# A change to a kernel

A Trainium2 kernel in raw Bass. Each change is traced through the code before it is run; then its result is given, and at the end why.

## The inputs

From the reference program:

~~~python
D_MODEL = 1024
BATCH = 1
SEQ = 2048
DEPTH = 1
DEC_BATCH = 1
DEC_SEQ = 32
PAST_LEN = 1024
CHUNK = 64
D_MIX = D_MODEL
C_CONV = D_MIX // 2
N_HEADS = 8
HEAD_DIM = (D_MIX - C_CONV) // N_HEADS
D_ATTN = N_HEADS * HEAD_DIM
D_IN = 2 * C_CONV + 3 * D_ATTN
CONV_W = 31
Q_BLOCK = 128
N_GROUPS = 4
EXPERTS_PER_GROUP = 8
N_EXPERTS = N_GROUPS * EXPERTS_PER_GROUP
TOP_K = 2
D_EXPERT = D_MODEL // 2
ROW_BLOCK = 128
EPS = 1e-6
kernel_name = "hymba_conformer_stickbreak_hmoe_stream"
_drawn_inputs = setup_inputs
def setup_inputs(seed: int = 0) -> dict:
    key = jax.random.key(seed)
    ks = jax.random.split(key, 24)
    f32 = jnp.float32
    nrm = lambda k, shape, s: jax.random.normal(k, shape, f32) * s
    L = DEPTH
    return {
        "x_prompt": nrm(ks[0], (BATCH, SEQ, D_MODEL), 1.0),
        "x_sample": nrm(ks[1], (DEC_BATCH, DEC_SEQ, D_MODEL), 1.0),
        "cache_k": nrm(ks[2], (L, DEC_BATCH, PAST_LEN, N_HEADS, HEAD_DIM), 1.0),
        "cache_v": nrm(ks[3], (L, DEC_BATCH, PAST_LEN, N_HEADS, HEAD_DIM), 1.0),
        "cache_conv": nrm(ks[4], (L, DEC_BATCH, CONV_W - 1, C_CONV), 0.5),
        "norm_mix_g": 1.0 + nrm(ks[5], (L, D_MODEL), 0.02),
        "w_in": nrm(ks[6], (L, D_MODEL, D_IN), D_MODEL ** -0.5),
        "conv_w": nrm(ks[7], (L, CONV_W, C_CONV), CONV_W ** -0.5),
        "conv_b": nrm(ks[8], (L, C_CONV), 0.02),
        "conv_ln_g": 1.0 + nrm(ks[9], (L, C_CONV), 0.02),
        "conv_ln_b": nrm(ks[10], (L, C_CONV), 0.02),
        "q_norm_g": 1.0 + nrm(ks[11], (L, HEAD_DIM), 0.02),
        "k_norm_g": 1.0 + nrm(ks[12], (L, HEAD_DIM), 0.02),
        "attn_out_g": 1.0 + nrm(ks[13], (L, N_HEADS, HEAD_DIM), 0.02),
        "w_out": nrm(ks[14], (L, D_MIX, D_MODEL), D_MIX ** -0.5),
        "norm_ffn_g": 1.0 + nrm(ks[15], (L, D_MODEL), 0.02),
        "w_router_group": nrm(ks[16], (L, D_MODEL, N_GROUPS), D_MODEL ** -0.5),
        "w_router_expert": nrm(ks[17], (L, D_MODEL, N_EXPERTS), D_MODEL ** -0.5),
        "w_exp_gate": nrm(ks[18], (L, N_EXPERTS, D_MODEL, D_EXPERT), D_MODEL ** -0.5),
        "w_exp_up": nrm(ks[19], (L, N_EXPERTS, D_MODEL, D_EXPERT), D_MODEL ** -0.5),
        "w_exp_down": nrm(ks[20], (L, N_EXPERTS, D_EXPERT, D_MODEL), D_EXPERT ** -0.5),
    }
def setup_inputs(seed=0):
    import zlib
    import numpy as np
    out = dict(_drawn_inputs(seed))
    spreads = {}
    factors = {'conv_ln_g': 3.51,
     'q_norm_g': 12.837,
     'k_norm_g': 9.733,
     'conv_ln_b': 5.888,
     'attn_out_g': 4.981,
     'norm_ffn_g': 3.393}
    for name, (base, spread) in spreads.items():
        noise = np.random.default_rng([zlib.crc32(name.encode()), seed]).standard_normal(out[name].shape)
        drawn = base * np.exp(spread * noise) if base else spread * noise
        out[name] = __import__('jax').numpy.asarray(drawn.astype(out[name].dtype))
    for name, factor in factors.items():
        out[name] = (out[name] * factor).astype(out[name].dtype)
    return out
~~~

## The kernel

This version passes the check below. Parts that the changes do not touch are left out, as marked.

~~~python
from contextlib import ExitStack
import concourse.bass as bass
from concourse import mybir
F32 = mybir.dt.float32
F32R = mybir.dt.float32r
I32 = mybir.dt.int32
ALU = mybir.AluOpType
ACT = mybir.ActivationFunctionType
AX = mybir.AxisListType
P = 128
D = 1024
KT = D // P
# ... lines 13 to 17 left out
SEQ, DEC, PAST = 2048, 32, 1024
PT = SEQ // P
NT = PT + 1
# ... lines 21 to 40 left out
def phase_project(nc, io, scr):
    with ExitStack() as ctx:
# ... lines 43 to 47 left out
        def sem(name):
            sems.append(nc.alloc_semaphore("p1_" + name))
# ... lines 50 to 107 left out
        def _(sp):
# ... lines 109 to 138 left out
            def body(p, t, s):
# ... lines 140 to 142 left out
                elif not first(p, 1):
# ... lines 144 to 160 left out
        def _(pe):
            def transpose_x(t, after_conv):
# ... lines 163 to 165 left out
                elif not first(t, 1):
# ... lines 167 to 170 left out
            def project(t, b, i):
# ... lines 172 to 178 left out
                elif c < 2:
                    pe.wait_ge(u_done, t)
                elif c < 4:
# ... lines 182 to 206 left out
            def ln2(t, b):
# ... lines 208 to 210 left out
                elif b == 0:
# ... lines 212 to 215 left out
            def ut_transpose(p, t, b):
# ... lines 217 to 219 left out
                elif last_pair(p):
                    pe.wait_ge(hist_done, PT // 2 + 1)
                elif not first(p, 2):
                    pe.wait_ge(act_ln, t - 2)
                elif not first(p, 1):
# ... lines 225 to 268 left out
        def _(act):
# ... lines 270 to 363 left out
        def _(dve):
# ... lines 365 to 423 left out
            def body(p, t, s):
# ... lines 425 to 427 left out
                def tile(t, b, steps):
                    conv_before(steps[0], steps[1])
# ... lines 430 to 432 left out
                    conv_before(steps[1], steps[2])
                    mean_squares(t, 0)
                    conv_before(steps[2], steps[3])
                    normalise(t, 0)
                    mean_squares(t, 1)
                    conv_before(steps[3], steps[4])
# ... lines 439 to 450 left out
        def _(pool):
# ... lines 452 to 460 left out
                hold(pool, sq_done, t + 1, passed)
                if not first(t, 2):
                    hold(pool, v_done, t - 1, passed)
                    hold(pool, u_done, t - 1, passed)
                pool.tensor_scalar(rtmp, ss[:, b:b + 1], 1.0 / D, EPS, ALU.mult, ALU.add).then_inc(rstd_step, 1)
                hold(pool, rstd_step, 2 * t + 1, passed)
                pool.tensor_tensor(rstd[:, b:b + 1], rtmp, mhalf[:, 0:1], ALU.pow).then_inc(rstd_step, 1)
                hold(pool, rstd_step, 2 * t + 2, passed)
                pool.tensor_scalar(rs2[:, b:b + 1], rstd[:, b:b + 1], rstd[:, b:b + 1], 1.0 / HD,
                                   ALU.mult, ALU.mult).then_inc(rstd_done, 1)
            def head_rms(t, b, n, ms, r):
                hold(pool, ms_done, 2 * t + n + 1, passed)
                if not first(t, 1):
                    hold(pool, qk_done, 2 * t - 1 + n, passed)
                pool.tensor_scalar(rqt, ms, rs2[:, b:b + 1], EPS, ALU.mult, ALU.add).then_inc(r_step, 1)
                hold(pool, r_step, 4 * t + 2 * n + 1, passed)
                pool.tensor_tensor(r, rqt, mhalf[:, :], ALU.pow).then_inc(r_step, 1)
                hold(pool, r_step, 4 * t + 2 * n + 2, passed)
                pool.tensor_scalar(r, r, rstd[:, b:b + 1], None, ALU.mult).then_inc(r_done, 1)
                hold(pool, r_done, 2 * t + n + 1, passed)
            def ln_scale(p, n):
                hold(pool, ln_stat, 4 * p + 2 * n, passed)
                if not first(p, 1):
                    hold(pool, normed_done, 2 * p, passed)
                pool.tensor_scalar(lnr[:, 0:n], mv[:, 0:n, 1], EPS, None, ALU.add).then_inc(ln_step, 1)
                hold(pool, ln_step, 3 * p + 1, passed)
                pool.tensor_tensor(lnr[:, 0:n], lnr[:, 0:n], mhalf[:, 0:n], ALU.pow).then_inc(ln_step, 1)
                hold(pool, ln_step, 3 * p + 2, passed)
                pool.tensor_tensor(lnm[:, 0:n], mv[:, 0:n, 0], lnr[:, 0:n], ALU.mult).then_inc(ln_step, 1)
                hold(pool, ln_step, 3 * p + 3, passed)
                pool.tensor_scalar(lnm[:, 0:n], lnm[:, 0:n], -1.0, None, ALU.mult).then_inc(ln_rs, 1)
            def ln_swish(t, b):
                hold(pool, act_ln, t + b + 1, passed)
                pool.tensor_tensor(normed[:, b, :], normed[:, b, :], sig, ALU.mult).then_inc(swish_done, 1)
            def key_gain(t):
                hold(pool, qk_done, 2 * t + 2, passed)
                k_heads = k_sb[:, :].rearrange("p (h d) -> p h d", h=NH)
                pool.tensor_tensor(k_heads, k_heads, gk[:, :].unsqueeze(1).broadcast_to([P, NH, HD]),
                                   ALU.mult).then_inc(kg_done, 1)
            inverse_rms(0, 0)
            def body(p, t, s):
                if not first(p, 2):
                    ln_swish(t - 4, 0)
                if not last_pair(p):
                    inverse_rms(t + 1, 1)
                head_rms(t, 0, 0, msq, rq)
                if not first(p, 2):
                    ln_swish(t - 4, 1)
                head_rms(t, 0, 1, msk, rk)
                key_gain(t)
                if not last_pair(p):
                    inverse_rms(t + 2, 0)
                    head_rms(t + 1, 1, 0, msq, rq)
                    head_rms(t + 1, 1, 1, msk, rk)
                    key_gain(t + 1)
                if not first(p, 1):
                    ln_scale(p - 1, 2)
            pairs(pool, body)
            ln_swish(PT - 2, 0)
            ln_swish(PT - 2, 1)
            ln_scale(PT // 2, 1)
            ln_swish(PT, 0)
    return sems
NKT = PT + PAST // P + 1
HG = NH // 2
GC = HG * HD
MAXU = 8
SCALE = HD ** -0.5
def key_tiles(t):
# ... lines 530 to 535 stand in the diff
            half = n if n <= MAXU else n // 2
            parts = [(0, n, False)] if n <= MAXU else [(half, n, False), (0, half, True)]
            units = [(t, h, lo, hi, more) for h in range(HG) for lo, hi, more in parts]
        else:
            units = [None] * 4
        jobs = []
        if t + 1 < PT:
            jobs.append(("k", t + 1))
        if g == 1 and 0 <= t - 2 < NT:
# ... lines 545 to 561 stand in the diff
def phase_attend(nc, io, scr, g, logits):
    with ExitStack() as ctx:
        pre = f"p2{g}_"
        def sb(name, shape, dt=F32):
            return ctx.enter_context(nc.sbuf_tensor(pre + name, shape, dt))
        def ps(name, shape):
            return ctx.enter_context(nc.psum_tensor(pre + name, shape, F32))
        sems = []
        def sem(name):
            sems.append(nc.alloc_semaphore(pre + name))
            return sems[-1]
        NB = 4 - g
        NA = 4
        UW = MAXU * P
        kt_sb = sb("kt", [P, HG, NKT * P], F32R)
        v_sb = sb("v", [P, NKT, GC])
        wo_hi = sb("wo_hi", [P, CT, D], F32R)
        wo_lo = sb("wo_lo", [P, CT, D], F32R)
        q_hi = sb("q_hi", [P, 2, HG, P], F32R)
        q_lo = sb("q_lo", [P, 2, HG, P], F32R)
        keep = sb("keep", [P, NB, UW + 4])
        wgt = sb("wgt", [P, NB, UW])
        at = sb("at", [P, NA, 4 * P])
        kd = sb("kd", [P, 2, HG, 2, HD])
        qd = sb("qd", [P, 2, HG, 2, HD])
        m_hi = sb("m_hi", [P, 2, CT, P], F32R)
        m_lo = sb("m_lo", [P, 2, CT, P], F32R)
        o_raw = sb("o_raw", [P, 2, GC])
        o_sq = sb("o_sq", [P, GC])
        o_n = sb("o_n", [P, 4, GC])
        y = sb("y", [P, 3, D])
        ident = sb("ident", [P, P])
        identb = sb("identb", [P, P], mybir.dt.bfloat16)
        mask = sb("mask", [P, P], mybir.dt.bfloat16)
        gq = sb("gq", [P, 1])
        go = sb("go", [P, CT])
        st = sb("st", [P, 40])
        oms, orr, ort = st[:, 0:4], st[:, 4:8], st[:, 8:12]
        ss, rt, rstd = st[:, 12:13], st[:, 13:14], st[:, 14:15]
        mhalf = sb("mhalf", [P, 4])
        if g == 0:
            c_ld = sb("c_ld", [P, 2, CT, P])
        else:
            o_a = sb("o_a", [P, 2, GC])
            g2 = sb("g2", [P, D])
            h2 = sb("h2", [P, 2, D])
            h2t = sb("h2t", [P, KT, P])
            wr = sb("wr", [P, KT, NR])
        raw = [wgt[:, 0, :], wgt[:, 1, :], wgt[:, 2, :], keep[:, 0, 0:UW]]
        zp = ps("zp", [P, 2, UW])
        tp = ps("tp", [P, 2, 4 * P])
        op = ps("op", [P, 4 * P])
        mp = ps("mp", [P, 4 * P])
        ready, const_in, raw_in = sem("ready"), sem("const_in"), [sem(f"raw_in{i}") for i in range(CT)]
        wo_hi_done, wo_lo_done = sem("wo_hi_done"), sem("wo_lo_done")
        k_in, q_in = [sem("k_in0"), sem("k_in1")], [sem("q_in0"), sem("q_in1")]
        mp_full, mp_free = sem("mp_full"), sem("mp_free")
        k_hi_done, k_done, q_hi_done, q_done = sem("k_hi_done"), sem("k_done"), sem("q_hi_done"), sem("q_done")
        z_done, sig_done, edge_done, scan_done, a_done = (sem("z_done"), sem("sig_done"), sem("edge_done"),
                                                          sem("scan_done"), sem("a_done"))
        t_done, cp_dve, cp_act, av_done = sem("t_done"), sem("cp_dve"), sem("cp_act"), sem("av_done")
        o_out, o_sq_done, o_ms, o_step, o_done = (sem("o_out"), sem("o_sq_done"), sem("o_ms"), sem("o_step"),
                                                  sem("o_done"))
        m_in, m_hi_done, m_done, wo_done = ([sem("m_in0"), sem("m_in1")], sem("m_hi_done"), sem("m_done"),
                                            sem("wo_done"))
        y_in = [sem(f"y_in{i}") for i in range(3)]
        y_done = sem("y_done")
        st_y, st_o, st_h = [[sem(f"st_{x}{i}") for i in range(n)] for x, n in (("y", 3), ("o", 4), ("h", 2))]
        ss_done, rs_step, h2_step, h2_done = sem("ss_done"), sem("rs_step"), sem("h2_step"), sem("h2_done")
        h2t_done, rt_done, lg_done = sem("h2t_done"), sem("rt_done"), sem("lg_done")
        steps = attention_steps(g)
        units = [step[3] for step in steps if step[3]]
        n_of = {u: i for i, u in enumerate(units)}
        last_of = {u[0]: i for i, u in enumerate(units)}
        halves, base = [], []
        for i, (_, _, lo, hi, _) in enumerate(units):
            base.append(len(halves))
            halves += [(i, a, min(a + 4, hi)) for a in range(lo, hi, 4)]
        by_act = [n % 4 == 3 for n in range(len(halves))]
        end_half = {t: base[i] + sum(1 for x in halves if x[0] == i) for t, i in last_of.items()}
        order = [("k", 0), ("q", 0)] + [job for step in steps for job in step[4] + step[5]]
        use = {job: n for n, job in enumerate(order)}
        k_order = [job[1] for job in order if job[0] == "k"]
        k_at = {kt: n for n, kt in enumerate(k_order)}
        def copies_before(n, act):
            return sum(1 for x in by_act[:n] if x == act)
        def copy_halves(eng, u, act):
            for n in range(base[u], base[u + 1] if u + 1 < len(units) else len(halves)):
                if by_act[n] != act:
                    continue
                _, a, e = halves[n]
                eng.wait_ge(t_done, n + 1)
                if n >= NA:
                    eng.wait_ge(av_done, n - NA + 1)
                dst, src = at[:, n % NA, 0:(e - a) * P], tp[:, n % 2, 0:(e - a) * P]
                if act:
                    eng.activation(dst, src, ACT.Copy).then_inc(cp_act, 1)
                else:
                    eng.tensor_copy(dst, src).then_inc(cp_dve, 1)
        block = ctx.enter_context(nc.Block())
        c0 = g * GC
        @block.sync
        def _(sp):
            sp.dma_start(gq[:, :], io["q_norm_g"]).then_inc(const_in, 16)
            sp.dma_start(go[:, :], io["attn_out_g"]).then_inc(const_in, 16)
            if g == 1:
                sp.dma_start(g2[:, :], io["norm_ffn_g"].partition_broadcast(P)).then_inc(const_in, 16)
                sp.dma_start(wr[:, :, :], io["w_router"]).then_inc(const_in, 16)
            def load_k(kt):
                n = k_at[kt]
                if kt < PT:
                    ksrc, vsrc, r = io["k_out"], io["v_out"], kt
                elif kt < NKT - 1:
                    ksrc, vsrc, r = io["cache_k"], io["cache_v"], kt - PT
                else:
                    ksrc, vsrc, r = io["k_out"], io["v_out"], PT
                if n >= 2:
                    sp.wait_ge(mp_full, use[("k", k_order[n - 2])] + 1)
                for a in range(2):
                    sp.dma_start(kd[:, n % 2, :, a, :],
                                 ksrc[r * P:(r + 1) * P, c0:c0 + GC].rearrange("p (h d) -> p h d", h=HG)
                                 ).then_inc(k_in[n % 2], 16)
                sp.dma_start(v_sb[:, kt, :], vsrc[r * P:(r + 1) * P, c0:c0 + GC]).then_inc(k_in[n % 2], 16)
            def load_q(t):
                if t >= 2:
                    sp.wait_ge(mp_full, use[("q", t - 2)] + 1)
                for a in range(2):
                    sp.dma_start(qd[:, t % 2, :, a, :],
                                 scr["q"][t * P:(t + 1) * P, c0:c0 + GC].rearrange("p (h d) -> p h d", h=HG)
                                 ).then_inc(q_in[t % 2], 16)
            def load_mix(t):
                if g == 0:
                    if t >= 2:
                        sp.wait_ge(m_done, t - 1)
                    sp.dma_start(c_ld[:, t % 2, :, :], scr["c"][:, :, t * P:(t + 1) * P]).then_inc(m_in[t % 2], 16)
                else:
                    if t >= 2:
                        sp.wait_ge(mp_full, use[("mix", t - 2)] + 1)
                    sp.dma_start(o_a[:, t % 2, :], scr["o"][t * P:(t + 1) * P, :]).then_inc(m_in[t % 2], 16)
            def load_y(t):
                if t >= 3:
                    sp.wait_ge(st_y[t % 3], 16 * (t // 3))
                    if g == 1:
# ... lines 705 to 729 stand in the diff
                if 0 <= t - lag < NT:
                    sp.wait_ge(y_done, 2 * (t - lag) + 2)
                    dst = scr["y"] if g == 0 else io["y_out"]
                    sp.dma_start(dst[(t - lag) * P:(t - lag + 1) * P, :], y[:, (t - lag) % 3, :]
                                 ).then_inc(st_y[(t - lag) % 3], 16)
                    if g == 1:
                        sp.wait_ge(h2_done, t - lag + 1)
                        sp.dma_start(scr["h2"][(t - lag) * P:(t - lag + 1) * P, :],
                                     h2[:, (t - lag) % 2, :]).then_inc(st_h[(t - lag) % 2], 16)
            for slots in (st_y, st_o) if g == 0 else (st_y, st_h):
                for i, s in enumerate(slots):
                    sp.wait_ge(s, 16 * len(range(i, NT, len(slots))))
        @block.tensor
        def _(pe):
            def job(j):
                if use[j]:
                    pe.wait_ge(mp_free, use[j])
                if j[0] in "kq":
                    n = k_at[j[1]] if j[0] == "k" else j[1]
                    if j[0] == "k":
                        pe.wait_ge(k_in[n % 2], 48 * (n // 2 + 1))
                    else:
                        pe.wait_ge(q_in[n % 2], 32 * (n // 2 + 1))
                    src = kd if j[0] == "k" else qd
                    for h in range(HG):
                        last = pe.transpose(mp[:, h * P:(h + 1) * P],
                                            src[:, n % 2, h, :, :].rearrange("p a d -> p (a d)"), ident[:, :])
                elif j[0] == "mix":
                    t = j[1]
                    pe.wait_ge(m_in[t % 2], 16 * (t // 2 + 1))
                    pe.wait_ge(o_done, t + 1)
                    for k in range(CT):
                        src = o_a[:, t % 2, :] if k < 2 else o_n[:, t % 4, :]
                        last = pe.transpose(mp[:, k * P:(k + 1) * P], src[:, (k % 2) * P:(k % 2 + 1) * P], ident[:, :])
                elif j[0] == "wo":
                    t, c = j[1], j[2]
                    pe.wait_ge(m_done, t + 1)
                    pe.wait_ge(m_hi_done, t + 1)
                    pe.wait_ge(wo_lo_done, CT)
                    pe.wait_ge(wo_hi_done, CT)
                    n = 0
                    for k in range(CT):
                        for ma, wa in ((m_hi, wo_hi), (m_hi, wo_lo), (m_lo, wo_hi)):
                            last = pe.matmul(mp[:, :], ma[:, t % 2, k, :], wa[:, k, c * C:(c + 1) * C],
                                             start=(n == 0), stop=(n == 3 * CT - 1))
                            n += 1
                    last.then_inc(wo_done, 1)
                    pe.wait_ge(wo_done, 2 * t + c + 1)
                    pe.sem_inc(mp_full, 1)
                    return
                elif j[0] == "h2t":
                    t, c = j[1], j[2]
                    pe.wait_ge(h2_done, t + 1)
                    for k in range(4):
                        last = pe.transpose(mp[:, k * P:(k + 1) * P],
                                            h2[:, t % 2, (4 * c + k) * P:(4 * c + k + 1) * P], ident[:, :])
                else:
                    t = j[1]
                    pe.wait_ge(h2t_done, 2 * t + 2)
                    for k in range(KT):
                        last = pe.matmul(mp[:, 0:NR], h2t[:, k, :], wr[:, k, :], start=(k == 0), stop=(k == KT - 1))
                last.then_inc(mp_full, 1)
            def scores(u):
                t, h, lo, hi, _ = unit = units[u]
                kb, n = key_tiles(t)
                if u >= 2:
                    pe.wait_ge(sig_done, u - 1)
                pe.wait_ge(q_done, t + 1)
                pe.wait_ge(k_done, k_at[kb + hi - 1] + 1)
                for a in range(lo, hi, 4):
                    e = min(a + 4, hi)
                    dst = zp[:, u % 2, (a - lo) * P:(e - lo) * P]
                    keys = kt_sb[:, h, (kb + a) * P:(kb + e) * P]
                    pe.matmul(dst, q_hi[:, t % 2, h, :], keys, start=True, stop=False)
                    if e == n:
                        pe.matmul(zp[:, u % 2, (n - 1 - lo) * P:(n - lo) * P], identb[:, :], mask[:, :],
                                  start=False, stop=False, skip_group_check=True)
                    last = pe.matmul(dst, q_lo[:, t % 2, h, :], keys, start=False, stop=True)
                last.then_inc(z_done, 1)
            def transpose_weights(u):
                lo = units[u][2]
                pe.wait_ge(a_done, u + 1)
                for n in range(base[u], end_of(u)):
                    _, a, e = halves[n]
                    if n >= 2:
                        pe.wait_ge(cp_act if by_act[n - 2] else cp_dve, copies_before(n - 1, by_act[n - 2]))
                    for i in range(a, e):
                        last = pe.transpose(tp[:, n % 2, (i - a) * P:(i - a + 1) * P],
                                            wgt[:, u % NB, (i - lo) * P:(i - lo + 1) * P], ident[:, :])
                    last.then_inc(t_done, 1)
            def end_of(u):
                return base[u + 1] if u + 1 < len(units) else len(halves)
            def values(u):
                t, h, lo, hi, _ = units[u]
                kb, _ = key_tiles(t)
                if h == 0 and u == first_unit(t):
                    if t:
                        pe.wait_ge(o_out, t)
                for n in range(base[u], end_of(u)):
                    _, a, e = halves[n]
                    pe.wait_ge(cp_act if by_act[n] else cp_dve, copies_before(n + 1, by_act[n]))
                    for i in range(a, e):
                        begin = u == first_unit(t) and n == base[u] and i == a
                        end = u == last_of[t] and n == end_of(u) - 1 and i == e - 1
                        last = pe.matmul(op[:, h * HD:(h + 1) * HD], at[:, n % NA, (i - a) * P:(i - a + 1) * P],
                                         v_sb[:, kb + i, h * HD:(h + 1) * HD], start=begin, stop=end,
                                         skip_group_check=True)
                    last.then_inc(av_done, 1)
            def first_unit(t):
                return last_of[t - 1] + 1 if t else 0
            pe.wait_ge(ready, 5)
# ... lines 841 to 850 stand in the diff
                    job(j)
                if s >= 3 and steps[s - 3][3]:
                    values(n_of[steps[s - 3][3]])
        @block.scalar
        def _(act):
            act.wait_ge(const_in, 16 * (2 if g == 0 else 4))
            def job(j):
                if j[0] not in ("k", "q", "mix", "h2t"):
                    return
                act.wait_ge(mp_full, use[j] + 1)
                if j[0] == "k":
                    act.activation(kt_sb[:, :, j[1] * P:(j[1] + 1) * P],
                                   mp[:, :].rearrange("p (h t) -> p h t", h=HG), ACT.Copy).then_inc(k_hi_done, 1)
                elif j[0] == "q":
                    t = j[1]
                    if t >= 2:
                        act.wait_ge(z_done, last_of[t - 2] + 1)
                    act.activation(q_hi[:, t % 2, :, :], mp[:, :].rearrange("p (h t) -> p h t", h=HG),
                                   ACT.Copy, scale=gq[:, 0:1]).then_inc(q_hi_done, 1)
                elif j[0] == "mix":
                    t = j[1]
                    if t >= 2:
                        act.wait_ge(wo_done, 2 * t - 2)
                    act.activation(m_hi[:, t % 2, :, :], mp[:, :].rearrange("p (h t) -> p h t", h=CT),
                                   ACT.Copy).then_inc(m_hi_done, 1)
                elif j[0] == "h2t":
                    t, c = j[1], j[2]
                    if t and c == 0:
                        act.wait_ge(mp_full, use[("route", t - 1)] + 1)
                    act.activation(h2t[:, 4 * c:4 * c + 4, :], mp[:, :].rearrange("p (h t) -> p h t", h=4),
                                   ACT.Copy).then_inc(h2t_done, 1)
                    act.wait_ge(h2t_done, 2 * t + c + 1)
                    act.sem_inc(mp_free, 1)
            for k in range(CT):
                act.wait_ge(raw_in[k], 16)
                if g == 0:
                    act.activation(wo_hi[:, k, :], raw[k], ACT.Copy).then_inc(wo_hi_done, 1)
                else:
                    act.activation(wo_hi[:, k, :], raw[k], ACT.Copy, scale=go[:, k:k + 1]).then_inc(wo_hi_done, 1)
            job(("k", 0))
# ... lines 891 to 896 stand in the diff
                    act.wait_ge(z_done, u + 1)
                    if u >= NB:
                        act.wait_ge(t_done, base[u - NB + 1])
                        act.wait_ge(edge_done, u - NB + 2)
                        act.wait_ge(scan_done, u - NB + 2)
# ... lines 902 to 909 stand in the diff
                        act.wait_ge(o_done, t - 2)
                    act.activation(o_raw[:, (t - 1) % 2, :], op[:, 0:GC], ACT.Copy).then_inc(o_out, 1)
                if s >= 2 and steps[s - 2][3]:
                    copy_halves(act, n_of[steps[s - 2][3]], True)
                for j in late_jobs:
                    job(j)
                if last_step and g == 1 and 0 <= t - 2 < NT:
                    act.wait_ge(y_done, 2 * (t - 2) + 2)
                    if t >= 3:
                        act.wait_ge(rs_step, 2 * (t - 2))
                    if t >= 4:
                        act.wait_ge(st_h[t % 2], 16 * (t // 2 - 1))
                        act.wait_ge(mp_full, use[("h2t", t - 4, 1)] + 1)
                    act.activation(h2[:, t % 2, :], y[:, (t - 2) % 3, :], ACT.Square,
                                   accum_out=ss).then_inc(ss_done, 1)
        @block.vector
        def _(dve):
            dve.wait_ge(const_in, 16 * (2 if g == 0 else 4))
            def heads(ap):
                return ap.rearrange("p (h t) -> p h t", h=HG)
            def job(j):
                if j[0] == "k":
                    dve.wait_ge(k_hi_done, k_at[j[1]] + 1)
                    low = kt_sb[64:128, :, j[1] * P:(j[1] + 1) * P]
                    dve.tensor_tensor(low, heads(mp[64:128, :]), low.bitcast(F32), ALU.subtract).then_inc(k_done, 1)
                    dve.wait_ge(k_done, k_at[j[1]] + 1)
                elif j[0] == "q":
                    t = j[1]
                    dve.wait_ge(q_hi_done, t + 1)
                    dve.scalar_tensor_tensor(q_lo[:, t % 2, :, :].rearrange("p h t -> p (h t)"), mp[:, :], gq[:, 0:1],
                                             q_hi[:, t % 2, :, :].rearrange("p h t -> p (h t)").bitcast(F32),
                                             ALU.mult, ALU.subtract).then_inc(q_done, 1)
                    dve.wait_ge(q_done, t + 1)
                elif j[0] == "mix":
                    t = j[1]
                    dve.wait_ge(m_hi_done, t + 1)
                    dve.tensor_tensor(m_lo[:, t % 2, :, :], heads(mp[:, :]), m_hi[:, t % 2, :, :].bitcast(F32),
                                      ALU.subtract).then_inc(m_done, 1)
                    dve.wait_ge(m_done, t + 1)
                elif j[0] == "wo":
                    t, c = j[1], j[2]
                    dve.wait_ge(mp_full, use[j] + 1)
                    dve.wait_ge(y_in[t % 3], 16 * (t // 3 + 1))
                    dve.tensor_tensor(y[:, t % 3, c * C:(c + 1) * C], mp[:, :], y[:, t % 3, c * C:(c + 1) * C],
                                      ALU.add).then_inc(y_done, 1)
                    dve.wait_ge(y_done, 2 * t + c + 1)
                elif j[0] == "route":
                    t = j[1]
                    dve.wait_ge(mp_full, use[j] + 1)
                    dve.tensor_copy(logits[:, t, :], mp[:, 0:NR]).then_inc(lg_done, 1)
                    dve.wait_ge(lg_done, t + 1)
                else:
                    return
                dve.sem_inc(mp_free, 1)
            for k in range(CT):
                dve.wait_ge(wo_hi_done, k + 1)
                if g == 0:
                    dve.tensor_tensor(wo_lo[:, k, :], raw[k], wo_hi[:, k, :].bitcast(F32),
                                      ALU.subtract).then_inc(wo_lo_done, 1)
                else:
                    dve.scalar_tensor_tensor(wo_lo[:, k, :], raw[k], go[:, k:k + 1],
                                             wo_hi[:, k, :].bitcast(F32), ALU.mult, ALU.subtract).then_inc(wo_lo_done, 1)
# ... lines 972 to 977 stand in the diff
                    dve.wait_ge(sig_done, u + 1)
                    dve.wait_ge(edge_done, u + 1)
                    part = keep[:, u % NB, w:0:-1]
                    if unit[4]:
# ... lines 982 to 989 stand in the diff
                    dve.wait_ge(o_sq_done, t)
                    if t >= 2:
                        dve.wait_ge(o_step, 2 * (t - 1))
                    dve.tensor_reduce(oms, o_sq[:, :].rearrange("p (h d) -> p h d", h=HG), AX.X,
                                      ALU.add).then_inc(o_ms, 1)
                for j in late_jobs:
                    job(j)
        @block.gpsimd
        def _(pool):
            pool.memset(ident[:, :], 0.0).then_inc(ready, 1)
            pool.memset(mask[:, :], 0.0).then_inc(ready, 1)
            pool.memset(mhalf[:, :], -0.5)
            pool.wait_ge(ready, 2)
            pool.affine_select(out=ident[:, :], in_=ident[:, :], compare_op=ALU.not_equal, fill=1.0, base=0,
                               pattern=[[-1, P]], channel_multiplier=1).then_inc(ready, 1)
            pool.affine_select(out=mask[:, :], in_=mask[:, :], compare_op=ALU.is_gt, fill=-1e30, base=0,
                               pattern=[[-1, P]], channel_multiplier=1).then_inc(ready, 1)
            pool.wait_ge(ready, 4)
            pool.tensor_copy(identb[:, :], ident[:, :]).then_inc(ready, 1)
            pool.wait_ge(ready, 5)
            def mix(t):
                pool.wait_ge(m_in[t % 2], 16 * (t // 2 + 1))
                if t >= 2:
                    pool.wait_ge(wo_done, 2 * t - 2)
                pool.tensor_copy(m_hi[:, t % 2, :, :], c_ld[:, t % 2, :, :]).then_inc(m_hi_done, 1)
                pool.wait_ge(m_hi_done, t + 1)
                pool.tensor_tensor(m_lo[:, t % 2, :, :], c_ld[:, t % 2, :, :], m_hi[:, t % 2, :, :].bitcast(F32),
                                   ALU.subtract).then_inc(m_done, 1)
            def edge(u):
                unit = units[u]
                w = (unit[3] - unit[2]) * P
                if u >= NB:
                    pool.wait_ge(a_done, u - NB + 1)
                if unit[4]:
                    pool.wait_ge(sig_done, u)
                    pool.tensor_copy(keep[:, u % NB, w:w + 1], keep[:, (u - 1) % NB, 0:1]).then_inc(edge_done, 1)
                else:
                    pool.memset(keep[:, u % NB, w:w + 1], 1.0).then_inc(edge_done, 1)
            pool.wait_ge(wo_lo_done, CT)
            edge(0)
            for s, (t, i, last_step, unit, jobs, late_jobs) in enumerate(steps):
                if g == 0 and i == 0 and t < NT:
                    mix(t)
                n = t - 1
                if i == 3 and 0 <= n < NT:
                    pool.wait_ge(o_out, t)
                    if n:
                        pool.wait_ge(o_ms, n)
                    pool.tensor_tensor(o_sq[:, :], o_raw[:, n % 2, :], o_raw[:, n % 2, :],
                                       ALU.mult).then_inc(o_sq_done, 1)
                if unit:
                    u = n_of[unit]
                    w = (unit[3] - unit[2]) * P
                    if u + 1 < len(units):
                        edge(u + 1)
                    pool.wait_ge(scan_done, u + 1)
                    pool.tensor_tensor(wgt[:, u % NB, 0:w], wgt[:, u % NB, 0:w], keep[:, u % NB, 1:w + 1],
                                       ALU.mult).then_inc(a_done, 1)
                if (i == 4 or i == 3 and last_step) and 0 <= n < NT:
                    pool.wait_ge(o_ms, t)
                    pool.tensor_scalar(ort, oms, 1.0 / HD, EPS, ALU.mult, ALU.add).then_inc(o_step, 1)
                    pool.wait_ge(o_step, 2 * n + 1)
                    if n:
                        pool.wait_ge(o_done, n)
                    pool.tensor_tensor(orr, ort, mhalf[:, :], ALU.pow).then_inc(o_step, 1)
                    pool.wait_ge(o_step, 2 * n + 2)
                    if n >= 4:
                        if g == 0:
                            pool.wait_ge(st_o[n % 4], 16 * (n // 4))
                        else:
                            pool.wait_ge(mp_full, use[("mix", n - 4)] + 1)
# ... lines 1061 to 1086 left out
def phase_moe(nc, io, scr, logits):
    with ExitStack() as ctx:
# ... lines 1089 to 1093 left out
        def sem(name):
            sems.append(nc.alloc_semaphore("p3_" + name))
# ... lines 1096 to 1108 left out
        before, ones = sb("before", [P, P], BF), sb("ones", [P, P], BF)
# ... lines 1110 to 1154 left out
        def _(sp):
# ... lines 1156 to 1188 left out
        def _(act):
# ... lines 1190 to 1239 left out
        def _(pe):
# ... lines 1241 to 1307 left out
        def _(dve):
# ... lines 1309 to 1430 left out
        def _(pool):
# ... lines 1432 to 1509 left out
def kernel(**inputs):
# ... lines 1511 to 1519 left out
    arrays = {
# ... lines 1521 to 1530 left out
        "cache_k": a["cache_k"][0, 0].reshape(PAST, C),
        "cache_v": a["cache_v"][0, 0].reshape(PAST, C),
# ... lines 1533 to 1553 left out
~~~

## The check

Each version is built for the chip and then run in the instruction-level simulator with its race detector on. The run must end, and the outputs must be finite and agree with the reference within bounds. A version can fail by a data race, a semaphore race, a deadlock, NaN or inf, wrong values, a read of memory that it has not written, or a refusal by the build. The simulator fills memory that was never written with NaN and refuses most reads of bytes that still belong to an earlier tile.

## Change 1, to the kernel above

~~~diff
--- before.py
+++ after.py
@@ -530,6 +530,7 @@
     return (0, t + 1) if t < PT else (PT, PAST // P + 1)
 def attention_steps(g):
     steps = []
+    past = iter([("k", PT + n) for n in range(PAST // P + 1)])
     for t in range(NT + 3):
         if t < NT:
             _, n = key_tiles(t)
@@ -545,17 +546,16 @@
             jobs.append(("mix", t - 2))
         if t + 1 < NT:
             jobs.append(("q", t + 1))
-        if g == 0 and 7 <= t < PT:
-            jobs.append(("k", PT + t - 7))
+        extra = [next(past) for _ in range(int(7 <= t < PT) if g == 0 else {0: 3, 1: 3, 2: 2, PT - 1: 1}.get(t, 0))]
         if 0 <= t - 2 * g < NT:
             jobs += [("wo", t - 2 * g, 0), ("wo", t - 2 * g, 1)]
-        if g == 1 and 7 <= t < PT:
-            jobs.append(("k", PT + t - 7))
+        jobs += extra
         if g == 1 and 0 <= t - 3 < NT:
             jobs += [("h2t", t - 3, 0), ("h2t", t - 3, 1), ("route", t - 3)]
         placed = [[] for _ in range(2 * len(units))]
+        every = 2 if len(jobs) <= len(units) else 1
         for n, job in enumerate(jobs):
-            placed[n * len(placed) // len(jobs)].append(job)
+            placed[n * len(placed) // every // len(jobs) * every].append(job)
         for i, unit in enumerate(units):
             steps.append((t, i, i == len(units) - 1, unit, placed[2 * i], placed[2 * i + 1]))
     return steps
@@ -705,25 +705,26 @@
                         sp.wait_ge(h2_step, t - 2)
                 src = io["x"] if g == 0 else scr["y"]
                 sp.dma_start(y[:, t % 3, :], src[t * P:(t + 1) * P, :]).then_inc(y_in[t % 3], 16)
+            def load_for(t):
+                for step in steps:
+                    for j in step[4] + step[5]:
+                        if step[0] != t:
+                            continue
+                        if j[0] == "k":
+                            load_k(j[1])
+                        elif j[0] == "q":
+                            load_q(j[1])
+                        elif j[0] == ("wo" if g == 0 else "mix") and j[-1] in (0, j[1]):
+                            load_mix(j[1])
+                            load_y(j[1])
             load_k(0)
             load_q(0)
             for k in range(CT):
                 sp.dma_start(raw[k], io["w_out"][(g * CT + k) * P:(g * CT + k + 1) * P, :]).then_inc(raw_in[k], 16)
-            load_k(1)
-            load_q(1)
-            load_mix(0)
-            load_y(0)
+            load_for(0)
             lag = 0 if g == 0 else 2
             for t in range(NT + 3):
-                if t + 2 < PT:
-                    load_k(t + 2)
-                if t + 2 < NT:
-                    load_q(t + 2)
-                if 6 <= t < PT - 1:
-                    load_k(PT + t - 6)
-                if 0 <= t - lag + 1 < NT and t - lag + 1 > 0:
-                    load_mix(t - lag + 1)
-                    load_y(t - lag + 1)
+                load_for(t + 1)
                 if 0 <= t - 1 < NT and g == 0:
                     sp.wait_ge(o_done, t)
                     sp.dma_start(scr["o"][(t - 1) * P:t * P, :], o_n[:, (t - 1) % 4, :]).then_inc(st_o[(t - 1) % 4], 16)
@@ -841,10 +842,10 @@
             job(("k", 0))
             job(("q", 0))
             for s, (t, i, last_step, unit, jobs, late_jobs) in enumerate(steps):
+                for j in jobs:
+                    job(j)
                 if unit:
                     scores(n_of[unit])
-                for j in jobs:
-                    job(j)
                 if s >= 2 and steps[s - 2][3]:
                     transpose_weights(n_of[steps[s - 2][3]])
                 for j in late_jobs:
@@ -891,6 +892,8 @@
             job(("q", 0))
             act.wait_ge(wo_lo_done, CT)
             for s, (t, i, last_step, unit, jobs, late_jobs) in enumerate(steps):
+                for j in jobs:
+                    job(j)
                 if unit:
                     u = n_of[unit]
                     w = (unit[3] - unit[2]) * P
@@ -902,8 +905,6 @@
                     act.activation(wgt[:, u % NB, 0:w], zp[:, u % 2, 0:w], ACT.Sigmoid, scale=SCALE)
                     act.activation(keep[:, u % NB, 0:w], zp[:, u % 2, 0:w], ACT.Sigmoid,
                                    scale=-SCALE).then_inc(sig_done, 1)
-                for j in jobs:
-                    job(j)
                 if i == 3 and 0 <= t - 1 < NT:
                     act.wait_ge(av_done, end_half[t - 1])
                     if t >= 3:
@@ -972,6 +973,8 @@
             job(("k", 0))
             job(("q", 0))
             for s, (t, i, last_step, unit, jobs, late_jobs) in enumerate(steps):
+                for j in jobs:
+                    job(j)
                 if unit:
                     u = n_of[unit]
                     w = (unit[3] - unit[2]) * P
@@ -982,8 +985,6 @@
                         dve.wait_ge(scan_done, u)
                     dve.tensor_tensor_scan(part, part, part, keep[:, (u - 1) % NB, 1:2] if unit[4] else 1.0,
                                            ALU.mult, ALU.bypass).then_inc(scan_done, 1)
-                for j in jobs:
-                    job(j)
                 if s >= 2 and steps[s - 2][3]:
                     copy_halves(dve, n_of[steps[s - 2][3]], False)
                 if i == 3 and 0 <= t - 1 < NT:
~~~

### Trace

**Step 1. The hunks in order.**
- `past = iter(...)`: supplies key tiles 16 to 24 one at a time.
- Job list: `extra` replaces both `7 <= t < PT` lines and follows the `wo` jobs. It touches `order`, `use`, `k_at` and the `mp_full`/`mp_free` counts.
- `every`: rounds placements to even slots, so those jobs land in `jobs` and not `late_jobs`.
- SP: `load_for(t)` replaces the fixed loads. It touches `kd`, `v_sb`, `qd`, `c_ld`, `o_a`, `y`, `k_in`, `q_in`, `m_in` and `y_in`.
- PE, ACT and DVE: `job(j)` over `jobs` moves ahead of scores, sigmoid and scan.

**Step 2. Does the iterator run dry or leave tiles out?** It holds PAST // P + 1 = 9 items. For g=0, t=7..15 draws one each, nine in all. For g=1, `{0: 3, 1: 3, 2: 2, PT - 1: 1}` draws 3+3+2+1 = 9. Neither case raises StopIteration, and `k_at` covers all 25 tiles.

**Step 3. Can placement run outside the list?** For g=0, t=0 the jobs are k1, q1, wo(0,0), wo(0,1). With J=4 and U=4, `every` is 2, giving slots 0, 2, 4, 6. For g=1, t=0 there are five jobs (k1, q1, k16, k17, k18), so `every` is 1 and the slots are 0, 1, 3, 4, 6. For g=1, t=2 there are seven jobs, in slots 0 to 6. At t=16, g=0, the two wo jobs on 8 units take slots 0 and 8. Order is kept and no index overruns. An empty job list never reaches the division.

**Step 4. Are keys ready in the order that scores waits for?** `pe.wait_ge(k_done, k_at[kb + hi - 1] + 1)` assumes that lower-numbered tiles of the range were produced first. In g=1 the order is k0, k1, k16, k17, k18, k2, k19, k20, k21, k3, k22, k23, k4, ..., k15, k24. Tiles 0..15 ascend within it, and so do 16..24, so reaching the highest covers the rest. The last, k24, comes in tile 15, before tile 16 reads it.

**Step 5. Can the moved jobs block each other?** PE, ACT and DVE all walk `jobs` first in a step, in the same order. At step (0,0), PE's k1 waits `mp_free` from q0, which ACT and DVE serve before their loops. At g=0, t=16, PE holds scores of (16,0) behind wo(16,0), which needs `m_done` 17. Pool reaches `mix(16)` after its multiply for (15,7), which needs that unit's scan. Its scores were issued a step earlier. `mix(16)` also waits `wo_done` 30, met by wo(14,1). No cycle appears. ACT's q(t+1) waits `z_done` of tile t-1, which is older than this step.

**Step 6. Which loads does `load_for` issue, and how often?** The filter is `j[0] == ("wo" if g == 0 else "mix") and j[-1] in (0, j[1])`. A mix job is ("mix", m), so j[-1] equals j[1] and it matches once. A wo job is ("wo", t, c), and the test becomes c in (0, t).
- t=0: c=0 matches. c=1 is tested against (0, 0) and does not.
- t=1: c=0 matches. c=1 is tested against (0, 1) and matches too.
- t=2: c=1 against (0, 2) does not match, and the same holds for every later t up to 16.

So in g=0, `load_for(1)` calls `load_mix(1)` and `load_y(1)` twice.

**Step 7. Does anything separate the two calls?** `load_for(1)` runs in SP's first loop trip. Its jobs are k2, q2, wo(1,0), wo(1,1). `load_k(2)` waits for k0's transpose and `load_q(2)` for q0's. Then come c_ld slot 1, y slot 1, c_ld slot 1, y slot 1. In `load_mix` the wait is under `if t >= 2`, and in `load_y` under `if t >= 3`, so neither guards t=1. Two DMAs write `c_ld[:, 1, :, :]` and two write `y[:, 1, :]` with no wait between. The DMA page of the Trainium skill says that DMAs on one queue are not ordered in their writes and that only the completion semaphore gives that order. These are unordered write pairs, even though the bytes are equal.

**Step 8. Do the consumers wait for both?** Pool's `mix(1)` waits `m_in[1]` at 16*(1//2+1) = 16, while 32 will arrive. Sixteen can be made up from partial increments of both DMAs, the hazard that the same page gives for two transfers sharing a semaphore. Pool then reads `c_ld` slot 1 beside a write that nothing orders. DVE's wo(1,0) waits `y_in[1]` at 16 and adds in place into `y[:, 1, 0:C]`, which the second load may overwrite, losing the sum.

**Step 9. Do the counts recover later?** They do not. `mix(3)` waits `m_in[1]` at 32, already reached by the duplicate, so Pool need not wait for tile 3's load. wo(4,0) waits `y_in[1]` at 32, likewise reached before tile 4's load lands. Each later use of slot 1 is one load short, so reads of `c_ld` and `y` race with their loads.

**Step 10. Remaining load paths.** For g=1 at t=0, `load_k(16)` has n=2 and waits for k0's `mp_full`, while `load_k(17)` waits for k1, which PE runs at step (0,0). Neither blocks. `load_y(3)` in g=0 is issued at SP t=2 and waits `st_y[0]` at 16, stored at SP t=0. SP at t=0 waits `y_done` 2, served by wo(0,0) and wo(0,1), whose loads came from `load_for(0)`. In g=1, `load_mix(m)` waits for mix(m-2), placed two tiles earlier. No hang arises.

**Step 11. Weighing.** The schedule, the iterator and the moved jobs hold up. The fault is the tuple test matching ("wo", 1, 1). It is present on every schedule and comes early in g=0. First met are the two unordered DMA writes into `c_ld` slot 1, then the pair into `y` slot 1. After them come Pool's and DVE's accesses beside the second loads. The ambiguous waits on `m_in[1]` and `y_in[1]` are also a semaphore race, but they are reached at tile 1's mix and wo, after the writes have overlapped. Wrong values would only follow from those. The forecast is a data race, with a semaphore race as the nearest alternative.

Verdict before the run: it fails with a data race (chance of passing: 4 in 100).

### Result

The version failed with a data race.

~~~text
RaceCondition: Single-core race (core 0)
WRITE(p20_c_ld) without proper synchronization with prior op WRITE(p20_c_ld) that updates p20_m_in1 to 16, but this WRITE only waited on p20_m_in1 >= 0 since its last clear or decrement (17 increments before that are not counted). Both are SDMA packets (numbered per (queue, engine) ring, over the whole run, in the order their producers registered them): prior is packets on HWDGE queue of SP (qSPDynamicHW) engines 0,1,2,3,4,5,6,7,8,9,10,11,12,13,14,15 (#172 on engine 0); current is packets on HWDGE queue of SP (qSPDynamicHW) engines 0,1,2,3,4,5,6,7,8,9,10,11,12,13,14,15 (#174 on engine 0): same [cut]
Prior Instruction I-4992 :  SP DMACopy out=[dt.float32@p20_c_ld_set+512:[[1024, 128], [128, 4], [1, 128]]] in=[dt.float32@scr_c_set+128:[[2176, 512], [1, 1], [1, 128]]] queue=qSPDynamicHW mode=Copy oob_is_err=True cce_op=AluOpType.bypass single_packet=False ant_dge_precooked=False  update:S[p20_m_in1]+=16
Current Instruction I-4994 :  SP DMACopy out=[dt.float32@p20_c_ld_set+512:[[1024, 128], [128, 4], [1, 128]]] in=[dt.float32@scr_c_set+128:[[2176, 512], [1, 1], [1, 128]]] queue=qSPDynamicHW mode=Copy oob_is_err=True cce_op=AluOpType.bypass single_packet=False ant_dge_precooked=False  update:S[p20_m_in1]+=16
~~~

## Trying a fix

Steps 6 and 7 found this fault: instructions I-4992 and I-4994 are the two `load_mix(1)` DMAs into `p20_c_ld` slot 1, each adding 16 to `p20_m_in1`. The repair must match `wo` jobs only at c = 0, which also cures the doubled `load_y(1)`.

~~~diff
--- before.py
+++ after.py
@@ -715,5 +715,5 @@
                         elif j[0] == "q":
                             load_q(j[1])
-                        elif j[0] == ("wo" if g == 0 else "mix") and j[-1] in (0, j[1]):
+                        elif j[0] == ("wo" if g == 0 else "mix") and j[2:] in ((), (0,)):
                             load_mix(j[1])
                             load_y(j[1])
~~~

`j[2:]` is empty for a mix job and `(c,)` for a wo job, so every tile gets one `load_mix` and one `load_y`, and the counts on `m_in` and `y_in` match their waits again. The patch adds no wait. What remains is a second fault in the moved jobs or the early cache-key loads of g=1, or in the left-out lines; the traced orders show no cycle, so a pass is likely. Chance of passing: 88 in 100.

The patched version passed the check.

The pass confirms that the repeated loads were the fault and that nothing else in the printed change fails in the simulator; the patched version was not run on a chip. It cures: each tile's mix and residual loads are issued once, with no wait added and no part of the change given up. The pass is for the change as a whole, so the iterator, the placement and the moved jobs are not proven one by one.

## Why change 1 failed

The rule that decides is on the DMA page of the Trainium skill: DMAs on one queue are not ordered in their writes, and only the full completion count orders them. Before the change SP called `load_mix` and `load_y` once per tile. The guards `if t >= 2` and `if t >= 3` rest on that, since a slot's first load needs no wait.

The two reported writes carry equal bytes, so that pair alone is benign. A chip is still exposed: the second y load may overwrite DVE's in-place sum, and `mix(3)` waits for a 32 that can be reached without its own load (not run).

The trace in hindsight. Step 6 decided it by putting ("wo", t, c) through the filter at t=0, 1 and 2, and step 7 followed the double call to the `c_ld` pair; both hold. The result confirms the unordered write pair. Steps 8 and 9 named further effects of the same double call, the ambiguous `m_in[1]` and `y_in[1]` waits and the later reads one load short. The patched version has neither, since one load per tile restores the counts.

To carry over. When loads become driven by a job list, run the selecting test on each tuple shape for the first few tiles and count the loads per tile, because a duplicate both races with its twin and leaves every later wait on that slot's semaphore one load short.
